# A change to a kernel

A Trainium2 kernel in raw Bass. Each change is traced through the code before it is run; then its result is given, and at the end why.

## The inputs

From the reference program:

~~~python
D_MODEL = 1024
BATCH = 1
SEQ = 512
DEPTH = 1
CHUNK = 64
MIX_WIDTH = D_MODEL
CONV_W = MIX_WIDTH // 2
LRU_W = MIX_WIDTH - CONV_W
N_CONV_HEADS = 8
N_LRU_HEADS = 8
CONV_HD = CONV_W // N_CONV_HEADS
LRU_HD = LRU_W // N_LRU_HEADS
SHORT_CONV_K = 3
LRU_CONV_K = 4
LRU_C = 8.0
N_IN = 3 * CONV_W + 2 * LRU_W
PEER_HEADS = 8
PEER_TOPK = 16
N_KEYS = 128
N_EXPERTS = N_KEYS * N_KEYS
PEER_DK = 128
PEER_DK_HALF = PEER_DK // 2
PEER_BLOCK = 128
EPS = 1e-6
MIX_WIDTH_2 = D_MODEL
MOBA_WIDTH = MIX_WIDTH_2 // 2
MOBA_HEAD_DIM = 64
MOBA_HEADS = MOBA_WIDTH // MOBA_HEAD_DIM
MOBA_BLOCK = 256
MOBA_TOPK = 3
QUERY_CHUNK = 128
GDN_WIDTH = MIX_WIDTH_2 - MOBA_WIDTH
GDN_HEAD_DIM = 128
GDN_HEADS = GDN_WIDTH // GDN_HEAD_DIM
GDN_CONV = 4
GDN_CHUNK = 64
IN_SPLITS = (MOBA_WIDTH,) * 4 + (GDN_WIDTH,) * 4 + (GDN_HEADS, GDN_HEADS)
IN_WIDTH = sum(IN_SPLITS)
RMS_EPS = 1e-6
NEG_INF = -1e30
_drawn_inputs = setup_inputs
def setup_inputs(seed=0):
    out = dict(first_inputs(seed))
    for name, value in second_inputs(seed + 1).items():
        if name != "x":
            out[name + "_2"] = value
    return out
def setup_inputs(seed=0):
    import zlib
    import numpy as np
    out = dict(_drawn_inputs(seed))
    spreads = {}
    factors = {'norm1_g': 3.989, 'b_r': 8.0, 'b_i': 8.0, 'gn_a': 7.615, 'gn_b': 7.588, 'norm2_g': 5.241}
    for name, (base, spread) in spreads.items():
        noise = np.random.default_rng([zlib.crc32(name.encode()), seed]).standard_normal(out[name].shape)
        drawn = base * np.exp(spread * noise) if base else spread * noise
        out[name] = __import__('jax').numpy.asarray(drawn.astype(out[name].dtype))
    for name, factor in factors.items():
        out[name] = (out[name] * factor).astype(out[name].dtype)
    return out
~~~

## The kernel

This version passes the check below. Parts that the changes do not touch are left out, as marked.

~~~python
from contextlib import ExitStack
import concourse.bass as bass
from concourse import mybir
P = 128
D = 1024
KC = D // P
T = 512
TB = T // P
F32 = mybir.dt.float32
F32R = mybir.dt.float32r
U32 = mybir.dt.uint32
ALU = mybir.AluOpType
# ... lines 13 to 17 left out
N_KEYS = 128
LOWEST = -3.0e38
RAW = 4
SPLIT = 2
U_IN = 0
U_OUT = U_IN + 20
U_Q = U_OUT + 8
U_EU = U_Q + 8
U_EV = U_EU + N_KEYS
U_IN2 = U_EV + N_KEYS
U_OUT2 = U_IN2 + 32
U_END = U_OUT2 + 8
QUAD = 4
WT = 32
GROUP = 4
ONEHOT = 16
TOK_PER_UNIT = 8
TD = 384
# ... lines 36 to 49 left out
N_COLS = _n
# ... lines 51 to 60 stand in the diff
    def attend():
        i = next(slots, None)
        if i is None:
            return
        if i >= 4 and i % 2:
            steps.append(("pv", i - 4))
        if 3 <= i < MH * TB + 3:
            steps.append(("turn", i - 3))
        if i < MH * TB:
            if i % 2 == 0:
                steps.append(("both_logits", i))
# ... lines 72 to 134 stand in the diff
    steps.append(("gout", 0))
# ... lines 136 to 142 stand in the diff
def _jobs():
    def job(name, readers=1):
        JOBS[name] = len(READERS)
        READERS.append(readers)
    for st in STEPS2:
        kind, n = st[0], st[1:]
# ... lines 149 to 168 left out
        if kind == "solve":
            job(("wt", *n))
            job(("u", *n))
# ... lines 172 to 178 stand in the diff
            job(("av", *n))
# ... lines 180 to 185 left out
        self.eng, self.sem, self.n, self.at = eng, sem, 0, None
    def post(self, ins):
        ins.then_inc(self.sem, 1)
        self.n += 1
        return self.n
    def wait(self):
        self.eng.wait_ge(self.sem, self.n if self.at is None else self.at + self.n)
    def link(self, ins):
        self.post(ins)
        self.wait()
def build(nc, A, out):
    with ExitStack() as ctx:
        def sb(name, shape, dt=F32):
            return ctx.enter_context(nc.sbuf_tensor(name, shape, dt))
        def sem(name):
            return ctx.enter_context(nc.semaphore(name))
        PS = ctx.enter_context(nc.psum_tensor("PS", [P, 8, 512], F32))
        xres = sb("xres", [P, KC, T])
        act_hi = sb("act_hi", [P, KC, T], F32R)
        act_lo = sb("act_lo", [P, KC, T], F32R)
        raw = sb("raw", [P, RAW, D])
        w_hi = sb("w_hi", [P, SPLIT, D], F32R)
        w_lo = sb("w_lo", [P, SPLIT, D], F32R)
        ident = sb("ident", [P, P])
        ones = sb("ones", [P, P])
        upper = sb("upper", [P, P])
# ... lines 212 to 218 left out
        def region(name, start, *shape, dt=None):
            n = 1
            for s in shape:
                n *= s
            assert start + n <= ARENA, (name, start + n)
            used[name] = (start, start + n)
            ap = arena[:, start:start + n]
            if dt is not None:
                ap = ap.bitcast(dt)
            if len(shape) == 2:
                ap = ap.rearrange("p (a b) -> p a b", a=shape[0])
            if len(shape) == 3:
                ap = ap.rearrange("p (a b c) -> p a b c", a=shape[0], b=shape[1])
            return ap
        def col(name, c=0, n=1):
            return cols[:, COLS[name] + c:COLS[name] + c + n]
        eps = small[:, 0:1]
# ... lines 236 to 242 left out
        sp = [small[:, 56 + 16 * i:60 + 16 * i] for i in range(6)]
# ... lines 244 to 254 left out
        sq = region("sq", 24600, 2, 512)
        rms = region("rms", 25624, 2, 512)
        tmp = region("tmp", 26648, 2, 512)
        fin2 = region("fin2", 26648, KC, P)
        rinv = region("rinv", 27672, 1, 512)[:, 0, :]
        hrms = region("hrms", 30040, 2, 8)
        hinv = region("hinv", 30056, 2, 8)
# ... lines 262 to 268 left out
        S = region("S", 0, TB * HEADS * 2, N_KEYS)
# ... lines 270 to 273 left out
        rows = [region(f"rows{i}", at, 1, D)[:, 0, :] for i, at in
                enumerate((26648, 29592, 24600, 25624, 16384, 17408, 14336, 15360, 9216, 10240, 11264, 0, 1024))]
# ... lines 276 to 279 left out
        level, shift, quot, back = (region(name, 15104 + P * n, 1, P, dt=U32)[:, 0, :]
                                    for n, name in enumerate(("level", "shift", "quot", "back")))
# ... lines 282 to 309 left out
        M1 = region("M1", 14336, 2, 512)
# ... lines 311 to 329 left out
        gres = region("gres", 12288, GH, T)
# ... lines 331 to 336 stand in the diff
        def cols2(at, n):
            return small2[:, at:at + n]
        ba = cols2(0, 32)
        beta, dx, dax, dexp, dz_, dt1, dt2, dacc, rate = (cols2(32 + 16 * i, 16) for i in range(9))
        gcum = cols2(176, 48)
        egcum = cols2(224, 48)
        ngc = cols2(272, 16)
# ... lines 344 to 349 stand in the diff
        psum_ = cols2(352, 32)
        prec = cols2(384, 32)
        hc2w = cols2(416, 48)
        def h4(ap):
            return ap.rearrange("p (h n) -> p h n", h=GH)
        LO, HI = slice(0, 64), slice(64, 128)
        def inverse(tb):
# ... lines 357 to 361 left out
        gates_d = dram("gates_d", [N_KEYS // QUAD, P, TD // WT, QUAD * WT])
        gel_d = dram("gel_d", [N_KEYS // QUAD, P, QUAD, TD])
# ... lines 364 to 376 left out
        unit_done = sem("unit_done")
        ada_done = sem("ada_done")
        sq_ready = sem("sq_ready")
        sq_used = sem("sq_used")
        sum_ready = sem("sum_ready")
        rms_ready = sem("rms_ready")
        rinv_ready = sem("rinv_ready")
# ... lines 384 to 386 left out
        c_tanh = sem("c_tanh")
        c_ready = sem("c_ready")
# ... lines 389 to 391 left out
        z_dve = sem("z_dve")
# ... lines 393 to 398 stand in the diff
        root_ready = sem("root_ready")
        y_ready = sem("y_ready")
        y_scaled = sem("y_scaled")
        spread_ready = sem("spread_ready")
        spread_ps = sem("spread_ps")
        x_ready = sem("x_ready")
# ... lines 405 to 414 left out
        hot_ready = sem("hot_ready")
# ... lines 416 to 422 stand in the diff
        rows_known = sem("rows_known")
# ... lines 424 to 444 left out
        x1_ready = sem("x1_ready")
        z_done = sem("z_done")
        s_full = sem("s_full")
# ... lines 448 to 454 stand in the diff
        p_dve = sem("p_dve")
# ... lines 456 to 458 left out
        norm_ready = sem("norm_ready")
# ... lines 460 to 463 left out
        rate_ready = sem("rate_ready")
        cum_in = sem("cum_in")
        cum_out = sem("cum_out")
        rows_in = sem("rows_in")
# ... lines 468 to 489 left out
        mx_ready = sem("mx_ready")
        out_ready = sem("out_ready")
        def bank(*name):
            return 2 + JOBS[name] % 4
        def wait_full(eng, *name):
            n = JOBS[name]
            eng.wait_ge(bank_full[n % 4], n // 4 + 1)
# ... lines 497 to 500 left out
        def unit_bank(n):
            return n % 4 if n < 12 else n % 2 if n < 32 else (n + 1) % 2
# ... lines 503 to 515 left out
        def freed(ins, *name):
            ins.then_inc(bank_free[JOBS[name] % 4], 1)
# ... lines 518 to 521 left out
        PE_SHARE = (2,)
        ADA_IN = {6: 4, 8: 5, 12: 6, 14: 7, U_OUT + 4: 8, U_OUT + 6: 9, U_Q + 3: 10, U_Q + 5: 11}
        WEIGHTED_AT = {8: 6, 10: 7, U_OUT + 2: 8, U_OUT + 4: 9}
        Y_ORDER = (0, 1, 4, 5, 6, 2, 7, 3)
# ... lines 526 to 535 left out
        X_ORDER = (0, 1, 2, 3, 4, 5, 6, 7)
# ... lines 537 to 543 stand in the diff
        GATES_IN = [[g for g in range(TD // GROUP) if (N2 - N1 - 1) * g // (TD // GROUP) == k - 1] for k in range(N2 - N1)]
        FIRST_ROW = 10
        DOTS_A, DOTS_B = 72, 51
# ... lines 547 to 573 left out
        def lowered(u):
            if u < U_EV:
                return lo_split, u + 1
            if u < U_IN2:
                n = u - U_EV
                if n % 4 == 3:
                    return dve_lo, n // 4 + 1
                return lo_split, U_EV + 3 * (n // 4) + n % 4 + 1
            return lo_split, u + 1 - N_KEYS // 4
# ... lines 583 to 595 left out
        def _(sp_):
# ... lines 597 to 630 left out
            for u in range(U_Q, U_EU):
# ... lines 632 to 634 left out
                if u - U_Q == 3:
                    sp_.wait_ge(pool_made, 3)
                    for c in range(2):
# ... lines 638 to 646 stand in the diff
                    sp_.dma_start(raw[:, k, :], A["expert_u"][bass.ds(r * RAW + (first + k), 1)].rearrange(
# ... lines 648 to 650 left out
            for b in range(2):
                sp_.wait_ge(gate_st[b], 16 * (TD // WT // 2))
# ... lines 653 to 676 left out
            for w in range(8):
                if w == 2:
# ... lines 679 to 686 stand in the diff
        def _(pool):
# ... lines 688 to 775 left out
            for st in STEPS2:
# ... lines 777 to 785 left out
                if kind == "mask":
# ... lines 787 to 789 left out
                    if n or tb >= 2:
# ... lines 791 to 793 left out
                        else:
# ... lines 795 to 800 stand in the diff
                if r is None:
                    pe.wait_ge(*lowered(u))
                else:
                    pe.wait_ge(lo_split, r + (u + 1))
                for i, c in enumerate(order):
                    if split is not None:
                        pe.wait_ge(alo_ready, split + i + 1)
                    for n, (w, x) in enumerate(((w_hi, act_hi), (w_lo, act_hi), (w_hi, act_lo))):
                        mm = pe.matmul(PS[:, bank, 0:n_tok], w[:, k % SPLIT, c * P:(c + 1) * P], x[:, c, 0:n_tok],
                                       start=(i == 0 and n == 0), stop=(i == KC - 1 and n == 2))
                    if between:
                        between(i, c)
                mm.then_inc(unit_done, 1)
# ... lines 814 to 830 left out
            def token_sums(src, bank, start, stop):
                for q in range(TB):
                    mm = pe.matmul(PS[:, bank, q:q + 1], src[:, q * P:(q + 1) * P], ones[:, 0:1],
                                   start=(start and q == 0), stop=stop, skip_group_check=True)
                return mm
# ... lines 836 to 841 left out
            def squares(first, count, index, mat):
                for c in range(count):
                    square_sum(first, c, count, index, mat)
# ... lines 845 to 1104 left out
            for st in STEPS2:
                kind, n, tb = st[0], st[1], st[-1]
                t = slice(tb * P, (tb + 1) * P)
                if kind == "unit":
                    if n == 0:
# ... lines 1110 to 1116 stand in the diff
                    elif n == 33:
# ... lines 1118 to 1136 stand in the diff
                    wait_free(pe, "ba")
                    for c in range(KC):
# ... lines 1139 to 1142 left out
                if kind == "rates_turned":
                    pe.wait_ge(ba_row, 1)
                    wait_free(pe, "bat")
                    for q in range(TB):
# ... lines 1147 to 1174 stand in the diff
                    pe.wait_ge(norm_ready, 8)
# ... lines 1176 to 1225 left out
                if kind == "gturn":
                    for h in range(GH):
                        wait_free(pe, "gt", h)
                        for q in range(TB):
                            pe.wait_ge(g_scaled, 4 * q + h + 1)
                            mm = pe.transpose(PS[:, bank("gt", h), q * P:(q + 1) * P], otok[:, h, q * P:(q + 1) * P], ident[:, :])
                        full(mm, "gt", h)
                if kind == "both_logits":
                    m, qb = n // 8, n // 2 % 4
# ... lines 1235 to 1241 stand in the diff
                        s64 = slice(64 * e, 64 * e + 64)
# ... lines 1243 to 1251 left out
                if kind == "pv":
# ... lines 1253 to 1259 left out
                    for kb in range(qb + 1):
                        for e in range(2):
                            mm = pe.matmul(PS[64 * e:64 * e + 64, 0, qb * P:(qb + 1) * P],
                                           avt[:, kb, P * m + 64 * e:P * m + 64 * e + 64], PT[e][:, kb * P:(kb + 1) * P],
# ... lines 1264 to 1271 stand in the diff
            def upper_part(u, k, r=None):
                at = (lambda v: v) if r is None else (lambda v: r + v)
# ... lines 1274 to 1280 left out
            def square(n, src):
# ... lines 1282 to 1284 left out
            def root(index, width):
                act.wait_ge(sum_ready, index + 1)
                if index >= 2:
                    act.wait_ge(rinv_ready, index - 1)
                act.activation(rms[:, index % 2, :], PS[:, 6 + index % 2, :], ACT.Sqrt, bias=eps,
                               scale=1.0 / width).then_inc(rms_ready, 1)
# ... lines 1291 to 1308 left out
            def norm_root(index):
                act.wait_ge(sum_ready, index + 1)
                act.activation(hrms[:, 0, 0:TB], PS[:, 6 + index % 2, 0:TB], ACT.Sqrt, bias=eps,
                               scale=1.0 / D).then_inc(rms_ready, 1)
                act.wait_ge(rinv_ready, index + 1)
                act.activation(tmp[:, 1, :].rearrange("p (a b) -> p a b", b=P),
# ... lines 1315 to 1322 stand in the diff
            act.wait_ge(pool_made, 2)
            norm_root(0)
# ... lines 1325 to 1504 left out
            for st in STEPS2:
                kind, n, tb = st[0], st[1], st[-1]
                t = slice(tb * P, (tb + 1) * P)
                if kind == "unit":
# ... lines 1509 to 1511 left out
                    if 24 <= n < 32:
                        if n >= 26:
                            act.wait_ge(z_done, n - 25)
                        act.wait_ge(p_dve, n + 1)
# ... lines 1516 to 1522 stand in the diff
                        act.wait_ge(cv_ready, n - 1)
                    act.activation(th2[:, n % 2, :], cvp(n), ACT.Tanh).then_inc(th_ready, 1)
# ... lines 1525 to 1549 stand in the diff
                    act.activation(beta.rearrange("p (q n) -> p q n", n=4), b3[:, :, 0:4], ACT.Tanh, scale=0.5).then_inc(rate_out, 1)
                    act.activation(ealog, col("alog", 0, 4), ACT.Exp).then_inc(rate_out, 1)
                    act.wait_ge(rate_in, 1)
                    act.activation(dexp, dax, ACT.Exp, scale=-1.0).then_inc(rate_out, 1)
# ... lines 1554 to 1570 left out
                if kind == "tokens":
                    wait_full(act, "kt", tb)
                    act.wait_ge(tok_dve, tb + 1)
                    for h in range(GH):
                        ins = act.activation(cv[:, 4 + h, t], PS[:, bank("kt", tb), h * P:(h + 1) * P], ACT.Copy,
                                             scale=egcum[:, 32 + 4 * tb + h:33 + 4 * tb + h])
# ... lines 1577 to 1580 left out
                if kind == "solve":
                    wait_full(act, "wt", tb)
                    freed(act.activation(Dm[:, tb, :], PS[:, bank("wt", tb), :], ACT.Copy), "wt", tb)
                    wait_full(act, "u", tb)
# ... lines 1585 to 1591 stand in the diff
                    freed(act.nop(), "o", tb)
                if kind == "values":
                    wait_full(act, "av", tb)
                    if tb == 0:
                        act.wait_ge(*lowered(U_OUT2 - 1))
                    act.activation(avt[:, tb, :], PS[:, bank("av", tb), :], ACT.Copy).then_inc(avt_ready, 1)
                    act.wait_ge(avt_ready, tb + 1)
                    freed(act.nop(), "av", tb)
                if kind == "gsquare":
                    if n == 0:
                        act.wait_ge(bank_full[JOBS[("o", 0)] % 4], JOBS[("o", 0)] // 4 + 1)
# ... lines 1603 to 1610 stand in the diff
                    act.activation(grms[:, own], gsum[:, own], ACT.Sqrt, bias=eps, scale=1.0 / P).then_inc(g_root, 1)
# ... lines 1612 to 1616 left out
                if kind == "turn":
# ... lines 1618 to 1621 left out
                    act.activation(PT[n % 2][:, 0:w], PS[:, 7, 0:w], ACT.Copy).then_inc(pt_ready, 1)
                if kind == "pv" and n % 8 == 7:
                    operand(32 + n // 8, chunk=n // 8)
                if kind == "gout":
                    act.wait_ge(pv_done, MH * TB)
# ... lines 1627 to 1634 stand in the diff
# ... lines 1635 to 1646 left out
            def invert(index, read=0, by=None):
                dve.wait_ge(rms_ready, index + 1)
                if read:
                    dve.wait_ge(by or tmp_ready, read)
                v.reciprocal(rinv, rms[:, index % 2, :]).then_inc(rinv_ready, 1)
                dve.wait_ge(rinv_ready, index + 1)
# ... lines 1653 to 1663 left out
            def norm_invert(index):
                dve.wait_ge(rms_ready, index + 1)
                v.reciprocal(hinv[:, 0, 0:TB], hrms[:, 0, 0:TB]).then_inc(rinv_ready, 1)
# ... lines 1667 to 1674 left out
            def weighted(h):
                if h >= 2:
                    dve.wait_ge(ada_done, h - 1)
                for c in range(4 if h in PE_SHARE else KC):
# ... lines 1679 to 1684 left out
                    else:
                        ins = v.scalar_tensor_tensor(out=acc[:, h % 2, :], in0=w, scalar=cs[:, c:c + 1], in1=acc[:, h % 2, :],
# ... lines 1687 to 1692 left out
            dve.wait_ge(c_tanh, 1)
            chain.link(v.scalar_tensor_tensor(out=cth, in0=cth, scalar=1.0, in1=col("c", 0, 8), op0=ALU.add, op1=ALU.mult))
            v.tensor_scalar(cs, cth, 0.5, None, ALU.mult).then_inc(c_ready, 1)
# ... lines 1696 to 1705 stand in the diff
            chain.link(v.tensor_scalar(dec, sp[2], -2.0, None, ALU.mult))
# ... lines 1707 to 1737 left out
            for m in range(4):
# ... lines 1739 to 1746 left out
                for k in range(1, 4):
                    ins = v.scalar_tensor_tensor(out=xc[:, m, :] if k == 3 else part, in0=xrp[:, m, k:k + 512], scalar=w[k],
# ... lines 1749 to 2011 left out
            for b in range(N_KEYS + 2):
                if 1 <= b <= N_KEYS:
                    lower_coef(b - 1)
# ... lines 2015 to 2021 stand in the diff
# ... lines 2022 to 2031 left out
            chain.post(v.tensor_tensor(fgain, col("fin", 0, 8), col("pre2", 0, 8), ALU.mult))
            chain.link(v.tensor_tensor(fsq, col("fin", 0, 8), col("fin", 0, 8), ALU.mult))
# ... lines 2034 to 2075 left out
            for st in STEPS2:
                kind, n, tb = st[0], st[1], st[-1]
                t = slice(tb * P, (tb + 1) * P)
                if kind == "conv":
# ... lines 2080 to 2086 left out
                    if n < 12:
# ... lines 2088 to 2090 left out
                        for k in range(1, 4):
                            ins = v.scalar_tensor_tensor(out=cvp(n), in0=cin[:, n % 2, k:k + 512], scalar=w[k],
# ... lines 2093 to 2101 left out
                if kind == "unit" and 12 <= n < 32:
                    dve.wait_ge(unit_done, U_IN2 + n + 1)
                    if n < 16:
                        v.scalar_tensor_tensor(out=aq[:, n - 12, :], in0=PS[:, n % 2, :], scalar=0.125, in1=rr,
                                               op0=ALU.mult, op1=ALU.mult).then_inc(p_dve, 1)
                    else:
# ... lines 2108 to 2110 left out
                            dve.wait_ge(conv_done, 12)
# ... lines 2112 to 2123 stand in the diff
                    dve.wait_ge(p_dve, 25 + k)
# ... lines 2125 to 2133 left out
                if kind == "rates_turned":
# ... lines 2135 to 2148 left out
                    chain.link(v.tensor_tensor(dacc.rearrange("p (q n) -> p q n", n=4), dacc.rearrange("p (q n) -> p q n", n=4),
                                               ealog.unsqueeze(1).to_broadcast([P, TB, 4]), ALU.mult))
# ... lines 2151 to 2164 stand in the diff
                    freed(dve.nop(), "cum")
                    chain.post(v.tensor_scalar(ngc, gcum[:, 0:16], -1.0, None, ALU.mult))
                    v.tensor_tensor(gcum[:, 32:48], gcum[:, 16:32], gcum[:, 0:16], ALU.subtract).then_inc(cum_in, 1)
# ... lines 2168 to 2178 stand in the diff
# ... lines 2179 to 2182 left out
                    wait_full(dve, "br", tb)
                    chain.link(v.tensor_tensor(KBd, AO[:, 0, :], PS[:, bank("br", tb), :], ALU.mult))
# ... lines 2185 to 2257 left out
                if kind == "groot":
                    own = slice(0, 12) if n == 0 else slice(12, 16)
                    dve.wait_ge(g_root, n + 1)
# ... lines 2261 to 2267 stand in the diff
                        wait_full(dve, "gt", h)
                        v.scalar_tensor_tensor(out=gres[:, h, :], in0=PS[:, bank("gt", h), :], scalar=hgdn, in1=dz[h],
                                               op0=ALU.mult, op1=ALU.mult).then_inc(gn_done, 1)
                    dve.wait_ge(gn_done, GH)
# ... lines 2272 to 2297 left out
                if kind == "pv" and n % 8 == 7:
# ... lines 2299 to 2305 left out
                                           op0=ALU.mult, op1=ALU.mult).then_inc(tmp_ready, 1)
# ... lines 2307 to 2322 stand in the diff
    u = w.reshape(KC, P, n, P).transpose(2, 1, 0, 3).reshape(n, P, D)
# ... lines 2324 to 2363 left out
~~~

## The check

Each version is built for the chip and then run in the instruction-level simulator with its race detector on. The run must end, and the outputs must be finite and agree with the reference within bounds. A version can fail by a data race, a semaphore race, a deadlock, NaN or inf, wrong values, a read of memory that it has not written, or a refusal by the build. The simulator fills memory that was never written with NaN and refuses most reads of bytes that still belong to an earlier tile.

## Change 1, to the kernel above

~~~diff
--- before.py
+++ after.py
@@ -51,10 +51,6 @@
 GH = 4
 LEVELS = 7
 MH = 8
-PARTS = 4
-INVERSE_FROM = 21
-ROWS_AT = (15, 17, 18, 19)
-DECAY_AT = (16, 17, 18, 20)
 def second_block_steps():
     steps = []
     slots = iter(range(MH * TB + 4))
@@ -72,63 +68,63 @@
             steps.append(("logits", i))
         if 1 <= i <= MH * TB:
             steps.append(("probs", i - 1))
-    def inverse_steps():
-        done = [("mask", 0, 0), ("mask", 0, 1)]
-        for level in range(LEVELS):
-            for what, tb in (("M", 0), ("M", 1), ("X", 0), ("M", 2), ("X", 1), ("M", 3), ("X", 2), ("X", 3)):
-                done.append((what, level, tb))
-                if what == "M" and 4 * level + tb + 2 < 4 * (LEVELS - 1):
-                    done.append(("mask", level + (tb + 2) // 4, (tb + 2) % 4))
-        return done
-    inverse = inverse_steps()
-    share = len([st for st in inverse if st[0] != "mask"]) / (PARTS * (32 - INVERSE_FROM))
-    owed = 0.0
-    for w in range(32):
-        if w >= INVERSE_FROM:
-            for k in range(PARTS):
-                steps.append(("part", w, k))
-                owed += share
-                while inverse and (owed >= 1 or inverse[0][0] == "mask"):
-                    owed -= inverse[0][0] != "mask"
-                    steps.append(inverse.pop(0))
-        if 3 <= w < 11:
-            steps.append(("square", w - 3))
+    for w in range(28):
+        if 12 <= w < 20:
+            steps.append(("square", w - 12))
         steps.append(("unit", w))
-        if 1 <= w <= 12:
+        if w == 2:
+            steps.append(("tanh", 0))
+        if 2 <= w <= 12:
             steps.append(("tanh", w - 1))
         if w <= 12:
             steps.append(("conv", w))
-        if 3 <= w < 11:
-            steps.append(("sum", w - 3))
-        if w in (6, 10):
-            steps.append(("norm_root", w // 10))
-        for n, at in enumerate((8, 9, 10, 11, 12, 12, 13, 13)):
-            if at == w:
-                steps += [("spread", n), ("scale", n)]
+        if 12 <= w < 20:
+            steps.append(("sum", w - 12))
+        if 13 <= w <= 20:
+            steps.append(("scale", w - 13))
         if w == 13:
             steps.append(("rates", 0))
         if w == 14:
             steps.append(("rates_turned", 0))
-        if w == 15:
+        if w == 16:
             steps.append(("cumulate", 0))
-        if w in ROWS_AT:
-            steps.append(("rows", ROWS_AT.index(w)))
-        if w in DECAY_AT:
-            steps.append(("products", DECAY_AT.index(w)))
-            steps.append(("decay", DECAY_AT.index(w)))
-    steps += inverse
-    steps += [("values", q) for q in range(TB)]
-    for kind, n in (("tokens", 0), ("tokens", 1), ("solve", 0), ("tokens", 2), ("solve", 1), ("read", 0), ("scan", 0),
-                    ("tokens", 3), ("solve", 2), ("read", 1), ("scan", 1), ("solve", 3), ("read", 2), ("scan", 2),
-                    ("read", 3), ("scan", 3)):
-        if (kind, n) != ("read", 0):
-            attend()
+        if w >= 20 and w % 2 == 0:
+            steps.append(("rows", w // 2 - 10))
+        if w >= 20 and w % 2 == 1:
+            steps.append(("products", w // 2 - 10))
+            steps.append(("decay", w // 2 - 10))
+    steps += [("unit", 28), ("mask", 0, 0), ("mask", 0, 1), ("unit", 29)]
+    fill = 30
+    for level in range(LEVELS):
+        for what, tb in (("M", 0), ("M", 1), ("X", 0), ("M", 2), ("X", 1), ("M", 3), ("X", 2), ("X", 3)):
+            if (what, level) == ("X", 0):
+                steps.append((what, level, tb))
+            if what == "X":
+                if fill < 32:
+                    steps.append(("unit", fill))
+                elif fill == 33:
+                    steps += [("values", q) for q in range(TB)]
+                    attend()
+                elif fill > 33 and not (level == 6 and tb % 2):
+                    attend()
+                fill += 1
+            if (what, level) != ("X", 0):
+                steps.append((what, level, tb))
+            if (what, level, tb) in (("X", 5, 1), ("X", 6, 1)):
+                steps.append(("tokens", level - 5))
+            if what == "M" and 4 * level + tb + 2 < 4 * (LEVELS - 1):
+                steps.append(("mask", level + (tb + 2) // 4, (tb + 2) % 4))
+    for kind, n in (("solve", 0), ("tokens", 2), ("solve", 1), ("read", 0), ("scan", 0), ("tokens", 3), ("solve", 2),
+                    ("read", 1), ("scan", 1), ("solve", 3), ("read", 2), ("scan", 2), ("read", 3), ("scan", 3)):
         steps.append((kind, n))
         if kind == "scan":
             steps.append(("gsquare", n))
-            if n >= 2:
-                steps.append(("groot", n - 2))
-        attend()
+            if n == 3:
+                steps.append(("groot", 1))
+        if (kind, n) == ("read", 3):
+            steps.append(("groot", 0))
+        if kind in ("tokens", "read", "scan"):
+            attend()
     steps.append(("gturn", 0))
     while len([st for st in steps if st[0] == "pv"]) < MH * TB // 2:
         attend()
@@ -136,7 +132,9 @@
     assert next(slots, None) is None, "the attention is not over"
     for c in range(KC):
         steps.append(("unit", 32 + c))
-    steps.append(("msum", 0))
+        if c:
+            steps.append(("msum", c - 1))
+    steps.append(("msum", KC - 1))
     return steps
 STEPS2 = second_block_steps()
 JOBS, READERS = {}, []
@@ -172,7 +170,7 @@
         if kind == "read" and n[0]:
             job(("ws", *n))
         if kind == "scan":
-            job(("o", *n))
+            job(("o", *n), 1 if n[0] < TB - 1 else 2)
             if n[0] < TB - 1:
                 job(("su", *n))
         if kind == "values":
@@ -331,6 +329,8 @@
         otok = cv[:, 8:12, :]
         gscratch = region("gscratch", 10240, 4, P)
         mx = region("mx", 0, KC, T)
+        end_sq = region("end_sq", 6144, 2, T)
+        end_wide = region("end_wide", 7168, TB, P)
         small2 = sb("small2", [P, 496])
         ba_hi = sb("ba_hi", [P, KC, 8], F32R)
         ba_lo = sb("ba_lo", [P, KC, 8], F32R)
@@ -344,6 +344,7 @@
         bge = cols2(288, 16)
         ealog = cols2(304, 4)
         hgdn = cols2(308, 1)
+        root_of = cols2(310, 1)
         nmax = cols2(320, 32)
         gsum = cols2(464, 16)
         grms = cols2(480, 16)
@@ -393,6 +394,8 @@
         xc_ready = sem("xc_ready")
         gates_ps = sem("gates_ps")
         gates_th = sem("gates_th")
+        lam_exp = sem("lam_exp")
+        lam_neg = sem("lam_neg")
         dec_ready = sem("dec_ready")
         s_ready = sem("s_ready")
         s_used = sem("s_used")
@@ -416,7 +419,8 @@
         gate_ps = sem("gate_ps")
         gate_sb = sem("gate_sb")
         gate_st = [sem("gate_st0"), sem("gate_st1")]
-        quad_in = [sem("quad_in0"), sem("quad_in1")]
+        gq_in = [sem("gq_in0"), sem("gq_in1")]
+        eq_in = [sem("eq_in0"), sem("eq_in1")]
         craw_ready = sem("craw_ready")
         hsum_ready = sem("hsum_ready")
         htok_ps = sem("htok_ps")
@@ -448,7 +452,6 @@
         pt_full = sem("pt_full")
         gn_done = sem("gn_done")
         gsq_ready = sem("gsq_ready")
-        mix_squared = sem("mix_squared")
         sq_added = sem("sq_added")
         g_root = sem("g_root")
         g_scaled = sem("g_scaled")
@@ -537,7 +540,10 @@
         X_BANK = (6, 7, 0, 1, 2, 3, 4, 5)
         VT_ACT, VT_DVE = (0, 2, 4, 1), (6, 7, 3, 5)
         S_BANK = (6, 1)
-        SPREADS = 10
+        END_SPREAD = 11
+        END_POOL = (0, 1, 2, 3, 4)
+        END_DVE = (0, 1, 5, 2, 6, 3, 4, 7)
+        END_ORDER = (0, 5, 1, 2, 6, 3, 4, 7)
         GATES = 5
         N1 = 75
         N2 = 122
@@ -638,9 +644,9 @@
                         sp_.dma_start(keys[64 * c:64 * c + 64, :, :], A["keys"][c]).then_inc(keys_in, 16)
             def quad(i, b):
                 sp_.dma_start(gate_q[:, b, :], gates_d[i].rearrange("a p c n -> (a p) (c n)") if not isinstance(i, int)
-                              else gates_d[i].rearrange("p c n -> p (c n)")).then_inc(quad_in[b], 16)
+                              else gates_d[i].rearrange("p c n -> p (c n)")).then_inc(gq_in[b], 16)
                 sp_.dma_start(gel_q[:, b, :], gel_d[i].rearrange("a p c n -> (a p) (c n)") if not isinstance(i, int)
-                              else gel_d[i].rearrange("p c n -> p (c n)")).then_inc(quad_in[b], 16)
+                              else gel_d[i].rearrange("p c n -> p (c n)")).then_inc(eq_in[b], 16)
             def expert_u(first, r):
                 for k in range(RAW):
                     sp_.wait_ge(lo_split, r * RAW + (U_EU + first + k - RAW + 1))
@@ -679,8 +685,11 @@
                     sp_.wait_ge(pv_done, MH * TB)
                     sp_.wait_ge(wu_ready, TB)
                 unit(U_OUT2 + w, A["w_out2"][w])
-            for c in range(KC):
-                sp_.wait_ge(out_ready, c + 1)
+            for c in END_ORDER:
+                if c in END_POOL:
+                    sp_.wait_ge(x1_ready, 8 + END_POOL.index(c) + 1)
+                else:
+                    sp_.wait_ge(out_ready, [i for i in END_DVE if i not in END_POOL].index(c) + 1)
                 sp_.dma_start(out[c * P:(c + 1) * P, :], xres[:, c, :]).then_inc(done_out, 16)
             sp_.wait_ge(done_out, 16 * KC)
         @block.gpsimd
@@ -795,6 +804,10 @@
                             pool.wait_ge(d_ready, TB + before[1] + 1)
                     pool.tensor_tensor(h4(AO[:, tb % 2, :]), h4(AT[:, tb, :]),
                                        masks[:, n, :].unsqueeze(1).to_broadcast([P, GH, P]), ALU.mult).then_inc(ao_ready, 1)
+            for i, c in enumerate(END_POOL):
+                pool.wait_ge(mx_ready, KC + i + 1)
+                pool.wait_ge(x_ready, 24)
+                pool.tensor_tensor(xres[:, c, :], xres[:, c, :], mx[:, c, :], ALU.add).then_inc(x1_ready, 1)
         @block.tensor
         def _(pe):
             def linear(u, k, bank, r=None, split=None, order=range(KC), between=None, n_tok=T):
@@ -1110,7 +1123,7 @@
                         pe.wait_ge(x_ready, 11)
                     if n == 1:
                         pe.wait_ge(x_ready, 16)
-                    if 4 <= n < INVERSE_FROM:
+                    if 4 <= n < 32:
                         pe.wait_ge(p_dve, n - (3 if n < 12 else 1))
                     if n == 32:
                         pe.wait_ge(l_ready, MH * TB)
@@ -1118,19 +1131,9 @@
                         pe.wait_ge(om_ready, 4)
                     elif n >= 34:
                         pe.wait_ge(mx_ready, n - 33)
-                    if not INVERSE_FROM <= n < 32:
-                        linear(U_IN2 + n, n, unit_bank(n), split={0: 24, 32: 32}.get(n),
-                               order=X_ORDER if n == 0 else range(KC), between=both_sums if n == 0 else None)
-                if kind == "part":
-                    if tb == 0:
-                        pe.wait_ge(p_dve, n - 1)
-                        pe.wait_ge(*lowered(U_IN2 + n))
-                    for c in range(KC // PARTS * tb, KC // PARTS * (tb + 1)):
-                        for i, (w, x) in enumerate(((w_hi, act_hi), (w_lo, act_hi), (w_hi, act_lo))):
-                            mm = pe.matmul(PS[:, unit_bank(n), :], w[:, n % SPLIT, c * P:(c + 1) * P], x[:, c, :],
-                                           start=(c == 0 and i == 0), stop=(c == KC - 1 and i == 2))
-                    if tb == PARTS - 1:
-                        mm.then_inc(unit_done, 1)
+                        pe.wait_ge(sq_ready, 40 + n - 33)
+                    linear(U_IN2 + n, n, unit_bank(n), split={0: 24, 32: 32}.get(n), order=X_ORDER if n == 0 else range(KC),
+                           between=both_sums if n == 0 else None)
                 if kind == "rates":
                     pe.wait_ge(ba_lo_r, 1)
                     pe.wait_ge(p_dve, 12)
@@ -1147,28 +1150,14 @@
                         mm = pe.transpose(PS[:, bank("bat"), 8 * q:8 * q + 8], th2[0:8, 0, q * P:(q + 1) * P], ident[0:8, 0:8])
                     full(mm, "bat")
                 if kind == "sum":
-                    if n % 4 == 0:
-                        pe.wait_ge(rms_ready, 12 + n // 4)
-                    pe.wait_ge(sq_ready, 32 + n + 1)
-                    for q in range(TB):
-                        mm = pe.matmul(PS[:, 6, 4 * n + q:4 * n + q + 1], sq[:, n % 2, q * P:(q + 1) * P], ones[:, 0:1],
-                                       start=True, stop=True)
-                    mm.then_inc(sq_used, 1)
-                if kind == "spread":
-                    pe.wait_ge(spread_ready, SPREADS + n + 1)
-                    if n:
-                        pe.wait_ge(norm_ready, n)
-                    for q in range(TB):
-                        mm = pe.matmul(PS[:, 7, q * P:(q + 1) * P], tmp[:, n % 2, q * P:(q + 1) * P], ident[:, :],
-                                       start=True, stop=True)
-                    mm.then_inc(spread_ps, 1)
+                    squares(32 + n, 1, 12 + n, ones)
                 if kind == "cumulate":
                     pe.wait_ge(rate_ready, 1)
                     wait_free(pe, "cum")
                     pe.matmul(PS[:, bank("cum"), 0:16], upper[:, :], rate, start=True, stop=True)
                     full(pe.matmul(PS[:, bank("cum"), 16:32], ones[:, :], rate, start=True, stop=True), "cum")
                 if kind == "products":
-                    pe.wait_ge(rows_in, 2 * GH * (tb + 1))
+                    pe.wait_ge(rows_in, tb + 1)
                     for name, src in (("gcr", 0), ("br", 1)):
                         wait_free(pe, name, tb)
                         full(pe.matmul(PS[:, bank(name, tb), :], ones[:, :], M1[:, src, :], start=True, stop=True), name, tb)
@@ -1235,7 +1224,7 @@
                     if n:
                         pe.wait_ge(l_ready, n)
                     else:
-                        pe.wait_ge(rms_ready, 14)
+                        pe.wait_ge(rms_ready, 20)
                         pe.wait_ge(p_dve, 20)
                         pe.wait_ge(p_dve, 32)
                     for e in range(2):
@@ -1264,8 +1253,16 @@
                                            start=(kb == 0), stop=(kb == qb))
                     mm.then_inc(pv_done, 2)
                 if kind == "msum":
-                    pe.wait_ge(mix_squared, 1)
-                    pe.matmul(PS[:, 6, :], ones[:, :], sq[:, 0, :], start=True, stop=True).then_inc(sum_ready, 1)
+                    pe.wait_ge(sq_ready, 40 + n + 1)
+                    token_sums(end_sq[:, n % 2, :], 6, n == 0, n == KC - 1).then_inc(sq_used, 1)
+                    if n == KC - 1:
+                        pe.wait_ge(sq_used, 40 + KC)
+                        pe.nop().then_inc(sum_ready, 1)
+                        pe.wait_ge(spread_ready, END_SPREAD)
+                        for q in range(TB):
+                            mm = pe.matmul(PS[:, 7, q * P:(q + 1) * P], end_wide[:, q, :], ident[:, :],
+                                           start=True, stop=True)
+                        mm.then_inc(spread_ps, 1)
         @block.scalar
         def _(act):
             chain = Chain(act, act_chain)
@@ -1315,8 +1312,8 @@
                                hinv[:, 0, 0:TB].unsqueeze(2).to_broadcast([P, TB, P]), ACT.Copy).then_inc(spread_ready, 1)
             act.wait_ge(consts_in, 16)
             act.activation(cth, col("c", 0, 8), ACT.Tanh, scale=0.5).then_inc(c_tanh, 1)
-            act.wait_ge(c_ready, 2)
-            act.activation(sp[1], sp[0], ACT.Exp, scale=-1.0).then_inc(c_tanh, 1)
+            act.wait_ge(lam_neg, 1)
+            act.activation(sp[1], sp[0], ACT.Exp, scale=-1.0).then_inc(lam_exp, 1)
             act.wait_ge(x_in, 16)
             for c in range(8):
                 square(c, xres[:, c, :])
@@ -1516,7 +1513,12 @@
                         src = az[:, n - 24, :] if n < 28 else dz[n - 28]
                         act.activation(tmp[:, n % 2, :], src, ACT.Tanh, scale=0.5).then_inc(z_th, 1)
                     if n >= 32:
-                        act.activation(mx[:, n - 32, :], PS[:, unit_bank(n), :], ACT.Copy).then_inc(mx_ready, 1)
+                        c = n - 32
+                        if c >= 2:
+                            act.wait_ge(sq_used, 40 + c - 1)
+                        act.activation(end_sq[:, c % 2, :], PS[:, unit_bank(n), :], ACT.Square).then_inc(sq_ready, 1)
+                        for i in ((0, KC - 1) if c == 0 else (c,) if c < KC - 1 else ()):
+                            act.activation(xres[:, i, :], xres[:, i, :], ACT.Copy, scale=col("fin", i)).then_inc(x_ready, 1)
                 if kind == "tanh":
                     act.wait_ge(conv_done, n + 1)
                     if n >= 2:
@@ -1525,25 +1527,8 @@
                 if kind == "square":
                     act.wait_ge(cv_ready, n + 1)
                     square(32 + n, cv[:, n, :])
-                if kind == "norm_root":
-                    own = slice(16 * n, 16 * n + 16)
-                    act.wait_ge(sq_used, 32 + 4 * (n + 1))
-                    act.activation(nmax[:, own], PS[:, 6, own], ACT.Sqrt, bias=eps).then_inc(rms_ready, 1)
-                if kind == "spread":
-                    act.wait_ge(rinv_ready, 13 + n // 4)
-                    if n >= 2:
-                        act.wait_ge(spread_ps, SPREADS + n - 1)
-                    act.activation(tmp[:, n % 2, :].rearrange("p (a b) -> p a b", b=P),
-                                   prec[:, 4 * n:4 * n + 4].unsqueeze(2).to_broadcast([P, TB, P]), ACT.Copy
-                                   ).then_inc(spread_ready, 1)
-                if kind == "rows":
-                    act.wait_ge(rate_ready, 1)
-                    if tb:
-                        wait_full(act, "br", tb - 1)
-                    for h in range(GH):
-                        k = 4 * tb + h
-                        act.activation(h4(M1[:, 0, :])[:, h, :], upper[:, :], ACT.Copy, scale=rate[:, k:k + 1]).then_inc(rows_in, 1)
-                        act.activation(h4(M1[:, 1, :])[:, h, :], ident[:, :], ACT.Copy, scale=beta[:, k:k + 1]).then_inc(rows_in, 1)
+                if kind == "sum":
+                    root(12 + n, 1)
                 if kind == "rates_turned":
                     act.wait_ge(ba_sb, 1)
                     b3 = ba.rearrange("p (q n) -> p q n", n=8)
@@ -1585,7 +1570,9 @@
                     act.activation(AT[:, tb, :], PS[:, bank("u", tb), :], ACT.Copy).then_inc(wu_ready, 1)
                     act.wait_ge(wu_ready, tb + 1)
                     freed(act.nop(), "u", tb)
-                if kind == "scan":
+                if kind == "scan" and n == TB - 1:
+                    act.activation(root_of, eps, ACT.Sqrt)
+                if kind == "scan" and n < TB - 1:
                     wait_full(act, "o", tb)
                     act.activation(otok[:, :, t], h4(PS[:, bank("o", tb), :]), ACT.Copy).then_inc(o_ready, 1)
                     act.wait_ge(o_ready, tb + 1)
@@ -1603,8 +1590,14 @@
                     for h in range(GH):
                         if n:
                             act.wait_ge(gsq_ready, 4 * (n - 1) + h + 1)
-                        act.activation(gscratch[:, h, :], otok[:, h, t], ACT.Square,
+                        if n == TB - 1 and h == 0:
+                            wait_full(act, "o", n)
+                        src = otok[:, h, t] if n < TB - 1 else PS[:, bank("o", n), h * P:(h + 1) * P]
+                        act.activation(gscratch[:, h, :], src, ACT.Square,
                                        accum_out=gsum[:, 4 * n + h:4 * n + h + 1]).then_inc(gsq_ready, 1)
+                    if n == TB - 1:
+                        act.wait_ge(gsq_ready, 4 * TB)
+                        freed(act.nop(), "o", n)
                 if kind == "groot":
                     own = slice(0, 12) if n == 0 else slice(12, 16)
                     act.wait_ge(gsq_ready, own.stop)
@@ -1627,8 +1620,11 @@
                     for h in range(GH):
                         act.wait_ge(gn_done, h + 1)
                         act.activation(act_hi[:, 4 + h, :], gres[:, h, :], ACT.Copy).then_inc(ahi_ready, 1)
-            act.wait_ge(sum_ready, 13)
-            act.activation(rms[:, 0, :], PS[:, 6, :], ACT.Sqrt, bias=eps, scale=1.0 / D).then_inc(rms_ready, 1)
+            act.wait_ge(sum_ready, 21)
+            act.activation(hrms[:, 0, 0:TB], PS[:, 6, 0:TB], ACT.Sqrt, bias=eps, scale=1.0 / D).then_inc(rms_ready, 1)
+            act.wait_ge(rinv_ready, 21)
+            act.activation(end_wide, hinv[:, 0, 0:TB].unsqueeze(2).to_broadcast([P, TB, P]), ACT.Copy
+                           ).then_inc(spread_ready, 1)
         @block.vector
         def _(dve):
             chain = Chain(dve, dve_chain)
@@ -1696,10 +1692,10 @@
             dve.wait_ge(c_ready, 1)
             lam = col("lam", 0, 4)
             chain.link(v.tensor_scalar(sp[2], lam, -1.0, None, ALU.mult))
-            v.tensor_tensor(sp[0], lam, sp[2], ALU.max).then_inc(c_ready, 1)
+            v.tensor_tensor(sp[0], lam, sp[2], ALU.max).then_inc(lam_neg, 1)
             chain.link(v.tensor_scalar(hbr, col("br", 0, 4), 0.5, None, ALU.mult))
             chain.link(v.tensor_scalar(hbi, col("bi", 0, 4), 0.5, None, ALU.mult))
-            dve.wait_ge(c_tanh, 2)
+            dve.wait_ge(lam_exp, 1)
             log1p(sp[3], sp[1], sp[4], sp[5], sp[0])
             chain.link(v.tensor_scalar(sp[2], sp[2], 0.0, None, ALU.max))
             chain.link(v.tensor_tensor(sp[2], sp[2], sp[0], ALU.add))
@@ -2015,7 +2011,8 @@
                 if b < N_KEYS:
                     q = b // QUAD % 2
                     if b % QUAD == 0:
-                        dve.wait_ge(quad_in[q], 32 * (b // 8 + 1))
+                        dve.wait_ge(gq_in[q], 16 * (b // 8 + 1))
+                        dve.wait_ge(eq_in[q], 16 * (b // 8 + 1))
                     weigh(b, q, b % QUAD)
                 if b >= 2 and (b - 2) % 4 == 3:
                     lower_one(b - 2)
@@ -2112,12 +2109,8 @@
                         v.tensor_tensor(dst, PS[:, n % 2, :], rr, ALU.mult).then_inc(p_dve, 1)
                 if kind == "unit" and n >= 32:
                     c = n - 32
-                    dve.wait_ge(mx_ready, c + 1)
-                    chain.link(v.tensor_tensor(sq[:, min(c, 1), :], mx[:, c, :], mx[:, c, :], ALU.mult))
-                    if c:
-                        chain.link(v.tensor_tensor(sq[:, 0, :], sq[:, 0, :], sq[:, 1, :], ALU.add))
-                    if c == KC - 1:
-                        dve.nop().then_inc(mix_squared, 1)
+                    dve.wait_ge(unit_done, U_IN2 + n + 1)
+                    v.tensor_scalar(mx[:, c, :], PS[:, unit_bank(n), :], col("post2", c), None, ALU.mult).then_inc(mx_ready, 1)
                 if (kind == "unit" and 25 <= n < 32) or (kind == "values" and n == 0):
                     k = n - 25 if kind == "unit" else 7
                     dve.wait_ge(z_th, k + 1)
@@ -2151,14 +2144,13 @@
                     chain.link(v.tensor_scalar(beta, beta, 0.5, 0.5, ALU.mult, ALU.add))
                     v.tensor_scalar(rate, dacc, -1.0, None, ALU.mult).then_inc(rate_ready, 1)
                     dve.wait_ge(rate_ready, 1)
-                if kind == "norm_root":
-                    own = slice(16 * n, 16 * n + 16)
-                    dve.wait_ge(rms_ready, 13 + n)
-                    v.reciprocal(prec[:, own], nmax[:, own]).then_inc(rinv_ready, 1)
                 if kind == "scale":
-                    dve.wait_ge(spread_ps, SPREADS + n + 1)
+                    if n:
+                        invert(12 + n, n, norm_ready)
+                    else:
+                        invert(12, 8, x1_ready)
                     v.scalar_tensor_tensor(out=cv[:, n, :], in0=cv[:, n, :], scalar=float(P) ** -0.5 if n < 4 else 1.0,
-                                           in1=PS[:, 7, :], op0=ALU.mult, op1=ALU.mult).then_inc(norm_ready, 1)
+                                           in1=rinv, op0=ALU.mult, op1=ALU.mult).then_inc(norm_ready, 1)
                 if kind == "cumulate":
                     wait_full(dve, "cum")
                     chain.link(v.tensor_copy(gcum[:, 0:32], PS[:, bank("cum"), 0:32]))
@@ -2168,11 +2160,18 @@
                     dve.wait_ge(cum_out, 1)
                     chain.link(v.tensor_tensor(bge, beta, egcum[:, 0:16], ALU.mult))
                 if kind == "rows":
+                    if tb:
+                        wait_full(dve, "br", tb - 1)
+                    for h in range(GH):
+                        k = 4 * tb + h
+                        chain.post(v.tensor_scalar(h4(M1[:, 0, :])[:, h, :], upper[:, :], rate[:, k:k + 1], None, ALU.mult))
+                        chain.post(v.tensor_scalar(h4(M1[:, 1, :])[:, h, :], ident[:, :], beta[:, k:k + 1], None, ALU.mult))
                     for own in (LO, HI):
                         chain.post(v.tensor_copy(Dq[own, tb, :].rearrange("p (k n) -> p k n", n=64),
                                                  ident[own, own].unsqueeze(1).to_broadcast([64, 2 * GH, 64])))
                     chain.post(v.memset(h4(DTm[:, tb, :])[HI, :, LO], 0.0))
                     chain.wait()
+                    dve.nop().then_inc(rows_in, 1)
                     dve.nop().then_inc(d_ready, 1)
                 if kind == "decay":
                     per_head(AO[:, 0, :], ("gcr", tb), ngc, 4 * tb, (ALU.add, ALU.min), 0.0)
@@ -2261,7 +2260,13 @@
                     chain.link(v.reciprocal(gsum[:, own], grms[:, own]))
                     for k in range(own.start, own.stop):
                         o = otok[:, k % 4, (k // 4) * P:(k // 4 + 1) * P]
-                        v.tensor_scalar(o, o, gsum[:, k:k + 1], None, ALU.mult).then_inc(g_scaled, 1)
+                        src = o if n == 0 else PS[:, bank("o", TB - 1), (k % 4) * P:(k % 4 + 1) * P]
+                        if k == 12:
+                            wait_full(dve, "o", TB - 1)
+                        v.tensor_scalar(o, src, gsum[:, k:k + 1], None, ALU.mult).then_inc(g_scaled, 1)
+                    if n:
+                        dve.wait_ge(g_scaled, 4 * TB)
+                        freed(dve.nop(), "o", TB - 1)
                 if kind == "gturn":
                     dve.wait_ge(wu_ready, TB)
                     for h in range(GH):
@@ -2307,16 +2312,19 @@
                     dve.wait_ge(tmp_ready, made(32 + m))
                     dve.nop().then_inc(om_ready, 1)
                     rest(32 + m, chunk=m)
-            dve.wait_ge(x1_ready, 8)
-            dve.wait_ge(gn_done, GH)
-            dve.wait_ge(rms_ready, 15)
-            v.reciprocal(rinv, rms[:, 0, :]).then_inc(rinv_ready, 1)
-            dve.wait_ge(rinv_ready, 15)
-            for c in range(8):
-                chain.link(v.scalar_tensor_tensor(out=mx[:, c, :], in0=mx[:, c, :], scalar=col("post2", c), in1=rinv,
-                                                  op0=ALU.mult, op1=ALU.mult))
-                v.scalar_tensor_tensor(out=xres[:, c, :], in0=xres[:, c, :], scalar=col("fin", c), in1=mx[:, c, :],
-                                       op0=ALU.mult, op1=ALU.add).then_inc(out_ready, 1)
+            norm_invert(20)
+            dve.wait_ge(spread_ps, END_SPREAD)
+            dve.wait_ge(x_ready, 24)
+            dve.wait_ge(mx_ready, KC)
+            done = 0
+            for c in END_DVE:
+                if c in END_POOL:
+                    v.tensor_tensor(mx[:, c, :], mx[:, c, :], PS[:, 7, :], ALU.mult).then_inc(mx_ready, 1)
+                else:
+                    turned = PS[:, 2 + done, :]
+                    chain.link(v.tensor_tensor(turned, mx[:, c, :], PS[:, 7, :], ALU.mult))
+                    v.tensor_tensor(xres[:, c, :], turned, xres[:, c, :], ALU.add).then_inc(out_ready, 1)
+                    done += 1
 def units(w, order=None):
     import numpy as np
     n = w.shape[1] // P
~~~

### Trace

1. Hunks in order.
- Constants PARTS, INVERSE_FROM, ROWS_AT and DECAY_AT go.
- `second_block_steps` is reordered: units whole, squares and sums at w=12..19, scales at 13..20, rows and decay at 20..27, masks from unit 28. `msum` becomes eight steps.
- Job `o` 3 gets two readers.
- New regions `end_sq` (6144..7168) and `end_wide` (7168..7680), column `root_of` (310), semaphores `lam_exp`, `lam_neg`, `gq_in`, `eq_in`.
- SP output order is split over `x1_ready` and `out_ready`.
- Pool adds five residual chunks.
- PE: `part` and `spread` go, `squares(32 + n, 1, 12 + n, ones)` comes, `msum` uses `token_sums` in bank 6 and a spread into bank 7.
- ACT: end squares, in-place `xres` scaling, `root(12 + n, 1)`, `rows` goes, `o` 3 stays in PSUM.
- DVE: `invert` per head, M1 rows, `mx` from PSUM, the new ending in banks 2, 3, 4 and 7.

2. Step list. Inverse X trips: fill 30 and 31 emit units 30 and 31, fill 32 emits nothing, fill 33 emits the values and the first attend. Levels 1 to 6 give 24 trips less two, so 22 attends, 23 in all. The tail loop gives ten more: tokens 2 and 3, four reads, four scans. That is 33 of 36 slots, and the `while` takes the rest. `_jobs` numbers jobs from the same STEPS2 that PE, ACT, DVE and Pool walk, so the bank order follows the new order.

3. Tanh 0 moves behind unit 2. Could ACT wait on itself? The printed wait is `cv_ready, n - 1` inside tanh, `conv_done, n + 1` before it, and PE unit 4 is the first with a `p_dve` wait (1). Tanh 0 needs conv 0 only. The printed lines form no cycle; the conv waits themselves are left out.

4. Counts of the normalisation. The old waits `rms_ready, 12 + n // 4` and `sq_ready, 32 + n + 1` show 12 and 32 beforehand. Eight roots now bring `sum_ready`, `rms_ready` and `rinv_ready` to 20 and `sq_ready` to 40. First trip: root 12 waits sum 13 and rinv 11; DVE `invert(12, 8, x1_ready)` waits rms 13. Middle: root 16 waits sum 17 and rinv 15, which scale 3 posts earlier in the list. Last: root 19 waits sum 20 and rinv 18. `invert` also waits `norm_ready` n before overwriting `rinv`. Whether `rr` shares its bytes with `rinv` lies in omitted lines. Attention starts with `rms_ready, 20`, which covers banks 6 and 7.

5. M1 rows. DVE writes both halves by posts, `chain.wait()` follows, then the nop raises `rows_in`; PE waits tb+1. For tb=1 DVE waits for `br` 0 full, issued after `gcr` 0 on PE, whose matmuls complete in program order. `d_ready` still rises once per tb. This handover is ordered.

6. `quad_in` splits into `gq_in` and `eq_in`. At b=0 DVE waits 16 on each, at b=8 32, at b=120 256. Each load has its own counter. `lam_neg` and `lam_exp` likewise replace the second count of the old pair, one increment each.

7. Output `o` 3. ACT skips the copy, squares from PSUM after `wait_full`, waits `gsq_ready` 16 and frees. DVE in groot 1 waits `g_root` 2, which ACT raises after 16 squares, then reads the bank and frees after `g_scaled` 16. Could the two readers meet? The `g_root` wait separates them. Job readers 2 match two `freed` calls. Groot 0 comes after read 3, with squares 0..11 already queued by gsquare 0..2. Gturn follows, so no cycle. `root_of` at 310 lies between `hgdn` (308) and `nmax` (320); nothing reads it, and `eps` is initialised.

8. End units. Unit 32 goes to bank 1, 33 to bank 0, 34 to bank 1 with waits `mx_ready` 1 and `sq_ready` 41; unit 39 to bank 0 waits 6 and 46. Both readers of each bank are thus held against PE's overwrite. ACT waits `sq_used` 41 for c=2, so `end_sq` is not overwritten early. Its bytes and those of `mx` held older data; unit 32 waits for attention and for all split chunks, which come after the DVE products. Full region lifetimes are left out.

9. Within one unit, ACT runs Square on `PS[:, unit_bank(n), :]` while DVE runs `tensor_scalar` on the same bank, both after the same `unit_done`. Does anything order them? No printed line does: DVE waits `unit_done`, ACT waits only `sq_used`. These are two reads, so no value changes by ordering in an ordinary race sense. The Trainium skill's PSUM page says that different engines reading one bank and quadrant at once collide on the chip. Whether the simulator's detector treats two reads as a conflict is not settled by the code. This stays open as the main risk.

10. Token sums. msum 0 has `start` only at q=0, which clears bank 6; q=1..3 overwrite clear columns, and later chunks accumulate. The PSUM page gives that rule. At c=7 the nop raises `sum_ready` after `sq_used` 48 is met. ACT waits 21, writes `hrms`; `norm_invert(20)` waits rms 21 and posts rinv 21; ACT writes `end_wide`, spread 11; PE waits END_SPREAD 11, writes bank 7, `spread_ps` 11. The old `SPREADS + n + 1` confirms 10 before. The product with the identity puts each token's inverse on every row, so the scale is right.

11. `xres` scaling. ACT touches 0 and 7 at c=0, then 1..6: eight increments, `x_ready` 16 to 24. Could it outrun the Pool writer of the first residual? ACT's root 14 waited `rinv_ready` 13, posted by DVE after `x1_ready` 8. That closes it. Pool and DVE wait 24.

12. Ending. DVE scales `mx` for 0,1,2,3,4, raising `mx_ready` 9..13 in that order; Pool waits the same. Chunks 5, 6, 7 go through banks 2, 3, 4 in fp32 with one PSUM input each, linked. Those banks last held `gt` jobs, read by DVE itself. Pool touches only SBUF. SP waits x1 9, out 1, x1 10, 11, out 2, x1 12, 13, out 3, matching the producers. The formula, mx·post2·inverse plus xres·fin, is unchanged.

13. Weighing. Counters, values and handovers agree throughout. The riskiest new access is the paired ACT and DVE read of one unit bank in step 9. Against PE's next write it is closed by `pe.wait_ge(sq_ready, 40 + n - 33)` together with `mx_ready`; between the two readers no data hazard exists, though a strict bank check could object. The forecast is a pass, with a PSUM bank conflict as the likeliest alternative.

Verdict before the run: it passes the check (chance of passing: 71 in 100).

### Result

The version failed with a data race.

~~~text
PsumBankConflict: PSUM bank conflict (core 0): Activation READ(PS) and the earlier DVE READ(PS) both use PSUM bank 1, partitions 0-31, and nothing orders them: the earlier instruction is DVE instruction #2266 and engine Activation is only synchronized with DVE instructions through #2265.
Prior Instruction I-15364 : DVE TensorScalarPtr wait:S[unit_done]>=325 out=[dt.float32@arena_set:[[31136, 128], [1, 512]]] in=[dt.float32@PS_set+512:[[4096, 128], [1, 512]], dt.float32@cols_set+32:[[205, 128], [1, 1]]] op0=AluOpType.mult reverse0=False op1=AluOpType.bypass reverse1=False apply_transpose=False is_tensor_scalar_addr=False is_scalar_tensor_tensor=False is_tensor_tensor_scan=False negate_second_output=False  update:S[mx_ready]++1
Current Instruction I-10673 : ACT Activation out=[dt.float32@arena_set+6144:[[31136, 128], [1, 512]]] in=[dt.float32@PS_set+512:[[4096, 128], [1, 512]], 0, 1, 0] func=ActivationFunctionType.Square  update:S[sq_ready]++1
~~~

## Trying a fix

Step 9 has it: at unit 32, bank 1, ACT's `Square` (I-10673) meets DVE's `TensorScalarPtr` (#2266, I-15364, `unit_done` 325). ACT knows DVE only through #2265. ACT must wait for `mx_ready` c + 1, raised by that read, in all eight units.

~~~diff
--- before.py
+++ after.py
@@ -1517,4 +1517,5 @@
                         if c >= 2:
                             act.wait_ge(sq_used, 40 + c - 1)
+                        act.wait_ge(mx_ready, c + 1)
                         act.activation(end_sq[:, c % 2, :], PS[:, unit_bank(n), :], ACT.Square).then_inc(sq_ready, 1)
                         for i in ((0, KC - 1) if c == 0 else (c,) if c < KC - 1 else ()):
~~~

DVE raises `mx_ready` once per end unit, in order, and waits only for `unit_done`, so ACT's new wait closes no cycle. PE already waits for both readers before reusing a bank from unit 34 on, and the next DVE read of that bank follows PE's write. No count changes. The remaining risk is a second fault behind this one, in the region reuse of `end_sq` and `end_wide` or in the new ending, which never ran. Chance of passing: 85 in 100.

The patched version passed the check.

The run confirms that the added wait cures the fault: all eight pairs of reads are ordered and the rest of the new ending passes the check; it was not run on a chip. The patch gives up the overlap of the two reads and nothing else of the change. "ACT must wait for `mx_ready` c + 1" is too strong: one reader has to wait, and DVE waiting for `sq_ready` 40 + c + 1 would also order them.

## Why change 1 failed

The Trainium skill's PSUM page gives the deciding rule: two engines that access one bank and quadrant need an order, reads against reads included. In the kernel before the change only ACT read the bank, copying it to `mx`; DVE squared from `mx` after `mx_ready`. On a chip the page measures ScalarE-read with VectorE-read as `PSUM_COLLISION` with mostly wrong data; no chip run of this kernel is shown.

The trace in hindsight. Step 9 found the exact pair and found no order, then failed to draw the verdict. It wrote "These are two reads, so no value changes by ordering in an ordinary race sense", and left the detector's view open. The PSUM page it cited counts reads against reads as a collision, which decides the case whatever value an ordinary race would leave. Step 13 repeated the fault. It was right that `pe.wait_ge(sq_ready, 40 + n - 33)` together with `mx_ready` holds off PE's next write, but for the two readers it said "no data hazard exists", against the wrong data that the page measures. Its "handovers agree throughout" was false for the same reason.

Step 4 has a slip: `rinv_ready` 15, needed by root 16, is posted by scale 2 at w = 15. Scale 3 posts 16, and comes after root 16 in the list. The conclusion of no cycle stands.

To carry over. When a change lets a second engine access a PSUM bank directly, look for an order between the two engines' accesses wherever they share a quadrant, two reads included. One wait or a chain of waits through another engine can give it. A shared wait on the producer, or a producer that waits for both readers before its next write, does not order the two reads.
